# A change to a kernel

A Trainium2 kernel in Tile for eight cores. Each change is traced through the code before it is run; then its result is given, and at the end why.

## The inputs

From the reference program:

~~~python
D_MODEL = 1024
BATCH = 1
SEQ = 512
DEPTH = 2
CHUNK = 64
Q_BLOCK = 128
CONV_K = 4
EPS = 1e-6
GLA_HEADS = 4
GLA_DK = 64
GLA_DV = 128
GLA_QK = GLA_HEADS * GLA_DK
GLA_WIDTH = GLA_HEADS * GLA_DV
GLA_GATE_RANK = 16
GLA_GATE_TEMP = 16.0
DIFF_HEADS = 4
DIFF_DH = 64
DIFF_DV = 2 * DIFF_DH
DIFF_QK = DIFF_HEADS * 2 * DIFF_DH
DIFF_WIDTH = DIFF_HEADS * DIFF_DV
MIX_WIDTH = GLA_WIDTH + DIFF_WIDTH
GLA_CONV_WIDTH = 2 * GLA_QK + GLA_WIDTH
SPLIT_SIZES = (GLA_QK, GLA_QK, GLA_WIDTH, GLA_GATE_RANK, GLA_WIDTH,
               DIFF_QK, DIFF_QK, DIFF_WIDTH, DIFF_WIDTH)
IN_WIDTH = 2 * GLA_QK + 2 * GLA_WIDTH + GLA_GATE_RANK + 2 * DIFF_QK + 2 * DIFF_WIDTH
DEPTH_2 = 1
CHUNK_2 = 128
A_WIDTH = D_MODEL
A_HEADS = 8
A_HEAD_DIM = A_WIDTH // A_HEADS
B_WIDTH = D_MODEL
B_GROUPS = 16
B_GROUP_DIM = B_WIDTH // B_GROUPS
CONV_WIDTH = 3
D_FF = ((8 * D_MODEL // 3 + 127) // 128) * 128
N_IN = 2 * A_WIDTH + 3 * B_WIDTH + 2 * D_MODEL
_drawn_inputs = setup_float32
def setup_float32(seed=0):
    out = dict(first_inputs(seed))
    for name, value in second_inputs(seed + 1).items():
        if name != "x":
            out[name + "_2"] = value
    return out
def setup_float32(seed=0):
    import zlib
    import numpy as np
    out = dict(_drawn_inputs(seed))
    spreads = {}
    factors = {'norm_g': 7.128,
     'w_gk': 3.165,
     'b_gk': 8.0,
     'gla_norm_g': 8.0,
     'qn_g': 8.0,
     'kn_g': 8.0,
     'lam_q1': 5.909,
     'lam_k1': 4.574,
     'lam_q2': 4.798,
     'lam_k2': 6.183,
     'diff_norm_g': 8.0,
     'sgu_norm_2': 200.0,
     'sgu_b_2': 200.0,
     'ffn2_norm_2': 83.912,
     'ffn1_norm_2': 8.0,
     'ffn1_w_in_2': 2.867,
     'ffn1_w_out_2': 2.875,
     'mix_norm_2': 5.925}
    for name, (base, spread) in spreads.items():
        noise = np.random.default_rng([zlib.crc32(name.encode()), seed]).standard_normal(out[name].shape)
        drawn = base * np.exp(spread * noise) if base else spread * noise
        out[name] = __import__('jax').numpy.asarray(drawn.astype(out[name].dtype))
    for name, factor in factors.items():
        out[name] = (out[name] * factor).astype(out[name].dtype)
    return out
def setup_inputs():
    return {k: jnp.asarray(v).astype(jnp.bfloat16) for k, v in setup_float32(0).items()}
~~~

## The kernel

This version passes the check below. Parts that the changes do not touch are left out, as marked.

~~~python
import math
import concourse.bass as bass
from concourse import mybir
from concourse.masks import make_identity
AF = mybir.ActivationFunctionType
ALU = mybir.AluOpType
AX = mybir.AxisListType
F32, BF, F16 = mybir.dt.float32, mybir.dt.bfloat16, mybir.dt.float16
G8 = [list(range(8))]
ALL = ("core_a", "core_b", "hbm")
T = 512
SC1 = 1.0 / 16.0
H = 256
# ... lines 14 to 35 left out
class Ev:
    def __init__(self):
        self.t = None
class Sched:
    def __init__(self, slots, w=0.12, wp=0.12, we=0.12):
        self.free = {}
        self.w, self.wp, self.we = w, wp, we
        self.slots = {k: [0.0] * n for k, n in slots.items()}
# ... lines 44 to 56 left out
    def pick(self, chains):
        best = None
        for c in chains:
            op = c[4]
            t = c[3]
            if isinstance(op, Ev):
# ... lines 63 to 69 left out
            else:
                eng, dur, fn, acq, rel = op
                st = max(t, self.free.get("PE" if eng == "PB" else eng, 0.0))
                if any(len(self.slots[a]) < acq.count(a) for a in acq):
                    continue
                for a in acq:
                    st = max(st, sorted(self.slots[a])[acq.count(a) - 1])
                c2 = (st + (self.wp if eng == "PB" else self.we if eng == "PE" else self.w) * c[0], c[0], c[1], c, st)
# ... lines 78 to 80 left out
    def run(self, stop=None, until=None):
        drain = False
        while self.chains:
# ... lines 84 to 98 left out
            if isinstance(op, Ev) or len(op) == 2:
# ... lines 100 to 111 left out
def O(eng, dur, fn, acq=None, rel=None):
    return (eng, dur, fn, acq or "", rel or "")
def kernel(tc, ins, outs):
    nc = tc.nc
    out = outs[0]
    PE, ACT, DVE, POOL, SP = nc.tensor, nc.scalar, nc.vector, nc.gpsimd, nc.sync
    ET = mybir.EngineType
    SET_LE = "natural_log_exp_and_others"
    with tc.sbuf_pool(name="sb", bufs=1) as pool, tc.psum_pool(name="ps", bufs=1) as pp, tc.manual_schedule(
        engines={ET.Activation, ET.SP, ET.PE, ET.DVE, ET.Pool}
    ):
        uid = [0]
        def sb(shape, dt=F32, tag=None, bufs=1):
            uid[0] += 1
            nm = f"{tag or 't'}_{uid[0]}"
# ... lines 127 to 135 left out
        def psB(shape=(128, 512), dt=F32):
            uid[0] += 1
            return pp.tile(list(shape), dt, name=f"pb{uid[0]}", tag="B", bufs=3)
# ... lines 139 to 143 left out
        def xchg(*items):
            with tc.collective(replica_groups=G8, shared_outs=[o for o, _, _ in items], sems=len(items)) as cc:
# ... lines 146 to 149 left out
                for n, (o, _, _) in enumerate(items):
                    cc.wait_inc(cc.sems[n], incs[n], acquire=[o])
        x_tok = sb([128, 4, 1024], BF, tag="xtok")
        def load_x(c):
            SP.dma_start(
# ... lines 155 to 158 left out
        SP.dma_start(out=rowsC[:], in_=ins["c"][0].rearrange("(k p) -> k p", p=128))
# ... lines 160 to 165 left out
        def load_ada(l, j):
            SP.dma_start(
# ... lines 168 to 173 left out
        def load_win(l, a=0, b=5):
# ... lines 175 to 181 left out
            for c0, n, off in offs[a:b]:
                SP.dma_start(
# ... lines 184 to 196 left out
        idb = sb([128, 128], BF)
        make_identity(nc, idb[:])
        id16 = sb([128, 128], F16)
        DVE.tensor_copy(id16[:], idb[:])
        ones_b = sb([128, 128], BF)
        DVE.memset(ones_b[:], 1.0)
# ... lines 203 to 223 left out
        upad = [sb([128, T + 3], F16) for _ in range(2)]
# ... lines 225 to 229 left out
        pc0 = psB([128, 16], BF)
        PE.transpose(pc0[:, 0:8], rowsC[:], idb[0:8, 0:8])
# ... lines 232 to 235 left out
        def sigm(dst, src, scale=-1.0):
            ACT.activation(dst, src, AF.Exp, scale=scale)
            ACT.activation(dst, dst, AF.Ln, bias=1.0)
            ACT.activation(dst, dst, AF.Exp, scale=-1.0)
# ... lines 240 to 247 left out
        def xtr(g, k2s):
            for k2 in k2s:
                pX = psA([128, 2, H], BF)
                for u in range(2):
                    k = 2 * k2 + u
                    for c in range(2):
                        PE.transpose(
                            pX[:, u, 128 * c : 128 * c + 128], x_tok[:, 2 * g + c, 128 * k : 128 * k + 128], idb[:]
                        )
                dst = xall[:, 2 * k2 : 2 * k2 + 2, H * g : H * g + H]
                if k2 % 2:
                    ACT.activation(dst, pX[:], AF.Copy)
# ... lines 260 to 267 left out
        pA = psB([128, 16], BF)
        PE.transpose(pA[:, 0:8], rowsA[:], idb[0:8, 0:8])
# ... lines 270 to 275 left out
        def ada(l, j):
            pm = psB([128, 2])
# ... lines 278 to 295 left out
        def c_ada(lj):
            for l, j in lj:
                pm = [None]
                def mm():
                    pm[0] = psB([128, 2])
                    for k in range(8):
                        PE.matmul(pm[0][:], wada[l][:, k, j, :], cv[:, k, :], start=(k == 0), stop=(k == 7))
                yield O("PE", 0.45, mm, "B")
                yield O("DVE", 0.07, lambda: DVE.tensor_copy(adat[:], pm[0][:]), None, "B")
# ... lines 305 to 330 left out
                    yield O("DVE", 0.07, lambda: DVE.tensor_copy(sh16[:, l : l + 1], mod[:, l, 0:1]))
        ada(0, 1)
        gsall = sb([128, 8, 1], F32)
        shall = [sb([128, 8, 1], F16) for _ in range(2)]
# ... lines 335 to 341 left out
        for half in range(2):
            cs = slice(64 * half, 64 * half + 64)
            SP.dma_start(out=rowsB[20:22, cs], in_=ins["qn_g"][:, :])
            SP.dma_start(out=rowsB[22:24, cs], in_=ins["kn_g"][:, :])
        SP.dma_start(out=rowsB[16:18, :], in_=ins["gla_norm_g"][:, :])
        SP.dma_start(out=rowsB[18:20, :], in_=ins["diff_norm_g"][:, :])
        for i, nm in enumerate(["lam_q1", "lam_k1", "lam_q2", "lam_k2"]):
            SP.dma_start(out=rowsB[26 + 2 * i : 28 + 2 * i, 0:64], in_=ins[nm][:, :])
        cw = ins["conv_w"]
        wgk = sb([16, 2, 128], BF)
        def load_wgk():
            for l in range(2):
                SP.dma_start(
# ... lines 355 to 357 left out
                SP.dma_start(out=rowsB[8 * l + 4 : 8 * l + 8, :], in_=cw[l, :, bass.ds(hd * 128 + 512, 128)])
            for half in range(2):
                cs = slice(64 * half, 64 * half + 64)
                SP.dma_start(out=rowsB[24:26, cs], in_=ins["b_gk"][:, bass.ds(hd * 64, 64)])
                SP.dma_start(
                    out=wgk[:, :, cs], in_=ins["w_gk"][:, :, bass.ds(hd * 64, 64)].rearrange("l r c -> r l c")
                )
            for i, nm in enumerate(["ffn1_norm_2", "mix_norm_2", "ffn2_norm_2"]):
                SP.dma_start(out=rowsB[34 + i : 35 + i, :], in_=ins[nm][:, :])
            SP.dma_start(out=rowsB[37:38, :], in_=ins["final_norm_2"][:].unsqueeze(0))
# ... lines 368 to 372 left out
        wo = [sb([128, 8, 128], BF) for _ in range(2)]
        def load_wo(l):
            SP.dma_start(out=wo[l][:], in_=ins["w_out"][l].rearrange("(k p) c -> p k c", p=128))
        xo = sb([128, 4, 128], BF)
        SP.dma_start(out=xo[:], in_=ins["x"][0, :, bass.ds(pid * 128, 128)].rearrange("(c p) d -> p c d", p=128))
# ... lines 378 to 391 left out
        def params():
            pC = psB([128, NB], BF)
            PE.transpose(pC[:], rowsB[:], idb[0:NB, 0:NB])
            DVE.tensor_copy(colB[:], pC[:])
        def c_par_gla(ev):
            yield O("DVE", 0.14, lambda: DVE.tensor_scalar(nwgk[:], wgk[:], -1.0, None, op0=ALU.mult))
            yield O("DVE", 0.07, lambda: DVE.tensor_scalar(nbgk[:], colB[:, 24:26], -1.0, None, op0=ALU.mult))
            def dg(l, j):
# ... lines 400 to 405 left out
                return O(
                    "ACT",
                    0.3,
                    lambda: ACT.activation(diag[:, l, j, :], id16[:], AF.Copy, scale=colB[:, 8 * l + j : 8 * l + j + 1]),
# ... lines 410 to 413 left out
            yield O("DVE", 0.07, lambda: DVE.tensor_scalar(gcol8[:], colB[:, 16:18], 0.125, None, op0=ALU.mult))
        def c_par_gla2():
            for j in range(8):
                yield O(
                    "ACT", 0.3, lambda: ACT.activation(diag[:, 1, j, :], id16[:], AF.Copy, scale=colB[:, 8 + j : 9 + j])
# ... lines 419 to 433 left out
        def c_par_diff2(ev):
# ... lines 435 to 448 left out
            def mm():
                pL[0] = psB([128, 4])
                PE.matmul(pL[0][:], ones_f[0:64, :], lamp[:], start=True, stop=True)
# ... lines 452 to 475 left out
        def scale_hi(t):
            cs = slice(128 * t, 128 * t + 128)
            for k in range(8):
                if t == 2:
                    ACT.activation(whi[:, k, cs], win[0][:, k, cs], AF.Copy, scale=gsall[:, k, :])
# ... lines 481 to 494 left out
        pss0 = psB()
        tmp = [sb([128, T], F32, tag="mz", bufs=4) for _ in range(4)]
        bias = sb([128, 4], F32, tag="bias", bufs=2)
        bias_ps = psB([128, 4])
        rB = None
        for t in range(2):
# ... lines 501 to 509 left out
            if t == 0:
                for k in range(8):
                    PE.matmul(pss0[:], ones_b[:], sqx[:, k, :], start=(k == 0), stop=(k == 7))
                ln0 = sb([128, T], F32, tag="w5")
                ACT.activation(ln0[:], pss0[:], AF.Ln, scale=1.0 / 1024.0, bias=cst[:, 2:3])
                rB = sb([128, T], F32, tag="rB0")
                ACT.activation(rB[:], ln0[:], AF.Exp, scale=-0.5)
# ... lines 517 to 528 left out
        def late0(S, evt):
# ... lines 530 to 534 left out
                    def mm():
                        if q == 0:
                            p[0] = psA()
                        for k in (2 * q, 2 * q + 1):
                            PE.matmul(
                                p[0][:],
                                whi[:, k, 128 * t : 128 * t + 128],
                                xall[:, k, :],
                                start=(k == 0),
                                stop=(k == 7),
                            )
                    yield O("PE", 0.53, mm, "A" if q == 0 else None)
                e = yield O("DVE", 0.6, lambda: DVE.tensor_tensor(tmp[t][:], p[0][:], rB[:], op=ALU.mult), None, "A")
                evt[t][0].t = evt[t][1].t = e
            def misc():
                yield from c_ada([(0, 2), (1, 1), (1, 0), (1, 2)])
            def xt():
                p = [None]
                def mm():
                    p[0] = psB([128, 512], BF)
                    for c in range(4):
                        PE.transpose(p[0][:, 128 * c : 128 * c + 128], xo[:, c, :], idb[:])
                yield O("PE", 0.45, mm, "B")
                yield O("ACT", 0.6, lambda: ACT.activation(xT0[:], p[0][:], AF.Copy), None, "B")
# ... lines 559 to 562 left out
        def c_sigm(buf, prio=0):
            yield O("ACT", 0.52, lambda: ACT.activation(buf, buf, AF.Exp, scale=-1.0))
            yield O("ACT", 0.52, lambda: ACT.activation(buf, buf, AF.Ln, bias=1.0))
            yield O("ACT", 0.52, lambda: ACT.activation(buf, buf, AF.Exp, scale=-1.0))
        def c_tail(po, zt, zbias, zs, gcol, osc, og, evo, evz, evdone, ts):
            sq, zsg, ln = ts
            yield evo
            yield O("ACT", 0.3, lambda: ACT.activation(sq[:], po[0], AF.Square, scale=osc))
            p = [None]
            def mm():
                p[0] = psB([128, H])
                PE.matmul(p[0][:], ones_b[:], sq[:], start=True, stop=True)
            yield O("PE", 0.2, mm, "B")
            yield evz
            yield O("DVE", 0.4, lambda: DVE.scalar_tensor_tensor(zsg[:], zt, zbias, zs, op0=ALU.add, op1=ALU.mult))
# ... lines 578 to 582 left out
            yield O(
                "ACT",
                0.36,
                lambda: ACT.activation(ln[:], p[0][:], AF.Ln, scale=1.0 / 128.0, bias=cst[:, 2:3]),
# ... lines 587 to 589 left out
            yield O("ACT", 0.31, lambda: ACT.activation(ln[:], ln[:], AF.Exp, scale=-0.5))
            t = yield O("DVE", 0.34, lambda: DVE.tensor_tensor(og, ln[:], zsg[:], op=ALU.mult))
# ... lines 592 to 604 left out
        def arm_tiles():
# ... lines 606 to 611 left out
            d["s16"] = [sb([64, 4, 128], F16, tag="gS16", bufs=2) for _ in range(2)]
            d["rc"] = [sb([128, 2], F32, tag="drc", bufs=2) for _ in range(2)]
            d["D"] = [sb([128, 2, 128], F16, tag="dD", bufs=2) for _ in range(2)]
            d["aT"] = [sb([128, 4, 128], F16, tag="daT", bufs=2) for _ in range(2)]
            d["ts"] = [(tmpf("sq", dt=BF), tmpf("w0"), tmpf("w1")) for _ in range(2)]
            d["po"] = psP([128, 2, H])
            DVE.memset(d["po"][0:1, 0, 0:1], 0.0)
            d["b2"] = [sb([128, 1], F32) for _ in range(2)]
            return d
        def c_sigm(buf):
            yield O("ACT", 0.52, lambda: ACT.activation(buf, buf, AF.Exp, scale=-1.0))
            yield O("ACT", 0.52, lambda: ACT.activation(buf, buf, AF.Ln, bias=1.0))
            yield O("ACT", 0.52, lambda: ACT.activation(buf, buf, AF.Exp, scale=-1.0))
        def c_z(h, tmp, bias, evt, evz):
# ... lines 626 to 632 left out
            yield O("ACT", 0.31, lambda: ACT.activation(z, z, AF.Exp, scale=-1.0))
            yield O("ACT", 0.31, lambda: ACT.activation(z, z, AF.Ln, bias=1.0))
            evz.t = yield O("ACT", 0.31, lambda: ACT.activation(z, z, AF.Exp, scale=-1.0))
        def gla(S, ctx, l, tmp, bias, og, tl, pr):
            evt = [[Ev(), Ev()] for _ in range(4)]
            evc, evdf, evkv, evo, evz, evd = [[Ev(), Ev()] for _ in range(6)]
# ... lines 639 to 642 left out
            def g_gate(h):
# ... lines 644 to 646 left out
                    "DVE", 0.2, lambda: DVE.tensor_scalar(gl[:, hs_], tmp[2][0:16, hs_], bias[0:16, 2:3], None, op0=ALU.add)
                )
                py = [None]
                def mm():
                    py[0] = psA([128, H])
                    PE.matmul(py[0][:], nwgk[:, l, :], gl[:, hs_], start=True, stop=True)
# ... lines 653 to 681 left out
                evdf[h].t = yield O(
                    "ACT", 0.31, lambda: ACT.activation(df[64:128, hs_], df[64:128, hs_], AF.Exp, scale=1.0 / 16.0)
                )
                yield O(
                    "ACT", 0.1, lambda: ACT.activation(avA[0:64, n4], cs3[0:64, n4, 63], AF.Exp, scale=-1.0 / 16.0)
                )
            def g_conv(h):
# ... lines 689 to 701 left out
                def mm():
                    p[0] = psA([128, 2, H])
                    for t in range(2):
                        for j in range(4):
                            PE.matmul(
                                p[0][:, t, :],
                                diag[:, l, 4 * t + j, :],
                                upad[t][:, j + H * h : j + H * h + H],
                                start=(j == 0),
                                stop=(j == 3),
                            )
                yield O("PE", 1.2, mm, "A")
                s = sg[:, h, :].rearrange("p (t c) -> p t c", t=2)
                yield O("DVE", 0.6, lambda: DVE.tensor_scalar(s, p[0][:], -44.0, None, op0=ALU.max))
                yield from c_sigm(sg[:, h, :])
                evc[h].t = yield O(
                    "DVE", 0.6, lambda: DVE.tensor_tensor(qvA[:, :, hs_], p[0][:], s, op=ALU.mult), None, "A"
                )
            def g_kv(h):
# ... lines 721 to 729 left out
                def tr():
                    pT[0] = psB([128, 2, 192], F16)
# ... lines 732 to 739 left out
                    "DVE", 0.28, lambda: DVE.tensor_copy(kvA[:, 2 * h : 2 * h + 2, :], pT[0][:]), None, "B"
                )
            def g_states(h):
# ... lines 743 to 746 left out
                def um():
                    for _ in range(2):
                        pu.append(psB([64, 2, 128]))
# ... lines 750 to 760 left out
                def rd(n):
                    yield evs[h][n]
                    g = 4 * h + n
                    yield O("ACT", 0.2, lambda: ACT.activation(S16[:, n, :], Sst[:, g, :], AF.Copy))
# ... lines 765 to 790 left out
            evs = [[Ev() for _ in range(4)] for _ in range(2)]
            ctx.update(evt=evt, evd=evd)
            evpar = Ev()
# ... lines 794 to 821 left out
        def diff(S, ctx, l, tmp, bias, og, tl, pr):
            evt = [[Ev(), Ev()] for _ in range(4)]
            evq2, evqk, evv, evz, evo, evd = [[Ev(), Ev()] for _ in range(6)]
# ... lines 825 to 831 left out
                    yield O("DVE", 0.07, lambda: DVE.tensor_tensor(b2[:], bias[:, 0:1], gqk[:, l : l + 1], op=ALU.mult))
# ... lines 833 to 839 left out
            def g_norm(h):
# ... lines 841 to 857 left out
                def mm():
                    p[0] = psB()
                    PE.matmul(p[0][:], (blk if l else blkf)[:], sq, start=True, stop=True)
                yield O("PE", 0.43 if l else 1.7, mm, "B")
                yield O(
                    "ACT",
                    0.57,
                    lambda: ACT.activation(rr[:], p[0][:], AF.Ln, scale=1.0 / 64.0, bias=cst[:, 2:3]),
# ... lines 866 to 868 left out
                yield O("ACT", 0.52, lambda: ACT.activation(rr[:], rr[:], AF.Exp, scale=-0.5))
                yield evq2[h]
                dst = qk1[:, :, hs_] if l else rr3
                yield O("DVE", 0.36, lambda: DVE.tensor_tensor(dst[:, 0, :], t2[:, hs_], rr3[:, 0, :], op=ALU.mult))
# ... lines 873 to 879 left out
                if l == 0:
                    yield O("ACT", 0.55, lambda: ACT.activation(qk0[:, 0, :, hs_], rr3, AF.Copy))
# ... lines 882 to 887 left out
            def g_v(h):
# ... lines 889 to 891 left out
                    "DVE", 0.25, lambda: DVE.tensor_scalar(v16[:, hs_], tmp[2][:, hs_], bias[:, 2:3], None, op0=ALU.add)
                )
                pT = [None]
                def tr():
                    pT[0] = psB([128, 2, 128], F16)
# ... lines 897 to 900 left out
                    "DVE", 0.2, lambda: DVE.tensor_copy(vTs[l][:, 2 * h : 2 * h + 2, :], pT[0][:]), None, "B"
# ... lines 902 to 912 left out
                def mm():
                    ps[0] = psA()
                    pr = [(qk1[ms, 0, qs], qk1[ms, 1, 0:n])]
                    if l == 0:
                        pr = [(qk0[ms, a, 0, qs], qk0[ms, b, 1, 0:n]) for a, b in ((0, 0), (1, 0), (0, 1))]
                    for z, (a, b) in enumerate(pr):
                        PE.matmul(ps[0][:, 0:n], a, b, start=(z == 0), stop=(z == len(pr) - 1))
                    PE.matmul(ps[0][:, n - 64 : n], arow[:], nrow[:], start=False, stop=True, skip_group_check=True)
# ... lines 921 to 942 left out
            def g_av(i, evp):
# ... lines 944 to 950 left out
                    "DVE", 0.08, lambda: DVE.tensor_tensor(rc[:, 1:2], rc[:, 1:2], nlam[:, l : l + 1], op=ALU.mult)
# ... lines 952 to 957 left out
                def mm():
                    pa[0] = psB([128, 4, 128])
                    for j in range(i + 1):
                        for m in range(2):
                            PE.matmul(
                                pa[0][:, j, :],
                                prA[i][m][:, 128 * j : 128 * j + 128],
                                D[:, m, :],
                                start=(m == 0),
                                stop=(m == 1),
                            )
# ... lines 969 to 1002 left out
            evp = [[Ev(), Ev()] for _ in range(4)]
            evgq, evnl = Ev(), Ev()
# ... lines 1005 to 1026 left out
        def ffn_pieces(i):
            w = ins[f"ffn{i+1}_w_in_2"][0]
            w2 = ins[f"ffn{i+1}_w_out_2"][0]
            def p1(kh, gu):
                d = fw1[i][:, 4 * kh : 4 * kh + 4, 352 * gu : 352 * gu + 352]
                return d, lambda: SP.dma_start(
# ... lines 1033 to 1037 left out
            def p2(k):
                if k < 2:
                    return fw2[i][:, k, :], lambda: SP.dma_start(out=fw2[i][:, k, :], in_=w2[128 * k : 128 * k + 128, :])
                return fw2[i][0:96, 2, :], lambda: SP.dma_start(out=fw2[i][0:96, 2, :], in_=w2[256:352, :])
            return [p1(kh, gu) for kh in range(2) for gu in range(2)] + [p2(k) for k in range(3)]
        def load_wm(j):
            SP.dma_start(
# ... lines 1045 to 1048 left out
        def c_send(h, x32, gcol, D, prio, extra=()):
            xs = tmpf("xs", dt=F16)
            D["evx"], D["evs"] = Ev(), Ev()
            yield O("DVE", 0.26, lambda: DVE.tensor_scalar(xs[:], x32[:], gcol, None, op0=ALU.mult))
            sq = tmpf("sqx", dt=BF)
            r = sb([1, H], F32, tag="ssr", bufs=2)
            def ssq():
                p = [None]
                def mm():
                    p[0] = psB([1, H])
                    PE.matmul(p[0][:], ones_b[:, 0:1], sq[:], start=True, stop=True)
                yield O("PE", 0.15, mm, "B")
                yield O("ACT", 0.33, lambda: ACT.activation(r[:], p[0][:], AF.Copy), None, "B")
            yield O("ACT", 0.31, lambda: ACT.activation(sq[:], x32[:], AF.Square))
            yield from ssq()
# ... lines 1064 to 1069 left out
        def c_norm(D, sc, epscol):
            D["evr"] = Ev()
            yield D["evx"]
            p = [None]
            def mm():
                p[0] = psB([128, H])
                PE.matmul(p[0][:], ones_f[0:8, :], D["ss"][:], start=True, stop=True)
# ... lines 1077 to 1079 left out
            yield O(
                "ACT",
                0.36,
                lambda: ACT.activation(
                    r[:], p[0][:], AF.Ln, scale=sc * sc / 1024.0, bias=cst[:, epscol : epscol + 1]
# ... lines 1085 to 1088 left out
            D["evr"].t = yield O("ACT", 0.31, lambda: ACT.activation(r[:], r[:], AF.Exp, scale=-0.5))
        def c_wout(l, h, oa, xold, gcol, X, D, sc, epscol, prio):
            p = [None]
            def mm():
                p[0] = psA([128, H])
                for k in range(8):
                    PE.matmul(p[0][:], wo[l][:, k, :], oa[:, k, :], start=(k == 0), stop=(k == 7))
# ... lines 1096 to 1106 left out
            yield from c_send(h, xn, gcol, D, prio, extra)
        def then_norm(g, D, sc, epscol):
            yield from g
            yield from c_norm(D, sc, epscol)
        def send_ops(l, oa, xold, gcol, xn, bufs, e):
# ... lines 1112 to 1114 left out
                def mm():
                    if q == 0:
                        p[0] = psA([128, H])
                    for k in range(4 * q, 4 * q + 4):
                        PE.matmul(p[0][:], wo[l][:, k, :], oa[:, k, :], start=(k == 0), stop=(k == 7))
# ... lines 1120 to 1128 left out
            yield O("DVE", 0.26, lambda: DVE.tensor_scalar(xs[:], xn[:], gcol, None, op0=ALU.mult))
            p2 = [None]
            def mm2():
                p2[0] = psB([1, H])
                PE.matmul(p2[0][:], ones_b[:, 0:1], sq[:], start=True, stop=True)
            yield O("PE", 0.15, mm2, "B")
            e.t = yield O("ACT", 0.33, lambda: ACT.activation(r[:], p2[0][:], AF.Copy), None, "B")
        def send_bufs():
            return tmpf("xs", dt=F16), tmpf("sqx", dt=BF), sb([1, H], F32, tag="ssr", bufs=2)
        def send(D, bufs, *extra):
            xs, _, r = bufs
# ... lines 1140 to 1142 left out
            D["evx"] = Ev()
# ... lines 1144 to 1149 left out
        def embed(S, prio, t, l, *args):
            e = Ev()
            S.add(prio, send_ops(l, V["o"], *args, V["bufs"], e), t)
            return e
        X = [tmpf("xT", bufs=4) for _ in range(2)]
# ... lines 1155 to 1157 left out
        rb1 = [tmpf("rB", bufs=3) for _ in range(2)]
        def project(S, ctx, h, prio, t0):
            evr = Ev()
            if h == 0:
                ctx["evb"] = Ev()
            def norm():
                p = [None]
                def mm():
                    p[0] = psB([128, H])
                    PE.matmul(p[0][:], ones_f[0:8, :], D1[h]["ss"][:], start=True, stop=True)
                yield O("PE", 0.43, mm, "B")
                r = rb1[h]
                yield O(
                    "ACT",
                    0.36,
                    lambda: ACT.activation(
                        r[:], p[0][:], AF.Ln, scale=SC1 * SC1 / 1024.0, bias=cst[:, 0:1]
# ... lines 1175 to 1178 left out
                evr.t = yield O("ACT", 0.31, lambda: ACT.activation(r[:], r[:], AF.Exp, scale=-0.5))
            def bias_():
                bp = [None]
                def mm():
                    bp[0] = psB([128, 4])
                    for u in range(4):
                        for k in range(8):
                            PE.matmul(
                                bp[0][:, u : u + 1],
                                win[1][:, k, 128 * u : 128 * u + 128],
                                shall[1][:, k, :],
                                start=(k == 0),
                                stop=(k == 7),
                            )
# ... lines 1193 to 1198 left out
                        def mm():
                            if u == 0 and q == 0:
                                p[0] = psA([128, 2, H])
                            t = 2 * t2 + u
                            for k in range(4 * q, 4 * q + 4):
                                PE.matmul(
                                    p[0][:, u, :],
                                    win[1][:, k, 128 * t : 128 * t + 128],
                                    D1[h]["hs"][:, k, :],
                                    start=(k == 0),
                                    stop=(k == 7),
                                )
# ... lines 1211 to 1230 left out
        XN = [[None, None] for _ in range(4)]
        DN = [[dict(), dict()] for _ in range(4)]
        XN[0][0] = tmpf("xT", bufs=4)
        og = [sb([128, H], F16, tag="og", bufs=2) for _ in range(2)]
# ... lines 1235 to 1264 left out
        hid0 = sb([128, 2, 3, H], BF, tag="Vb")
        mgt = sb([128, 2, 2, H], F32, tag="W0")
        rbA = tmpf("rB", bufs=3)
        def first_in(S, prio, t0):
            evr = Ev()
            evh = [Ev() for _ in range(3)]
            def norm():
                p = [None]
                def mm():
                    p[0] = psB([128, H])
                    PE.matmul(p[0][:], ones_f[0:8, :], DN[0][0]["ss"][:], start=True, stop=True)
                yield O("PE", 0.43, mm, "B")
                yield O(
                    "ACT",
                    0.36,
                    lambda: ACT.activation(rbA[:], p[0][:], AF.Ln, scale=SC2 * SC2 / 1024.0, bias=cst[:, 1:2]),
# ... lines 1281 to 1283 left out
                evr.t = yield O("ACT", 0.31, lambda: ACT.activation(rbA[:], rbA[:], AF.Exp, scale=-0.5))
            def main(t):
                m = sizes[t]
                evu = Ev()
# ... lines 1288 to 1290 left out
                        def mm():
                            if gu == 0 and q == 0:
                                p[0] = psA([128, 2, H])
                            c0 = 352 * gu + 128 * t
                            for k in range(4 * q, 4 * q + 4):
                                PE.matmul(
                                    p[0][0:m, gu, :],
                                    fw1[0][:, k, c0 : c0 + m],
                                    DN[0][0]["hs"][:, k, :],
                                    start=(k == 0),
                                    stop=(k == 7),
                                )
# ... lines 1303 to 1307 left out
                yield evh[t]
                yield O("NOP", 0.0, lambda: None, None, "A")
            def tail(t, p, evu):
                m = sizes[t]
                yield evr
                if t == 2:
                    yield evh[0]
                g1, c = mgt[0:m, t % 2, 0, :], mgt[0:m, t % 2, 1, :]
                rb = rbA[0:m, :]
                yield O("DVE", 0.34, lambda: DVE.tensor_tensor(g1, p[0][0:m, 0, :], rb, op=ALU.mult), "M")
                yield O("DVE", 0.2, lambda: DVE.tensor_scalar(c, g1, -44.0, None, op0=ALU.max))
                yield O("ACT", 0.31, lambda: ACT.activation(c, c, AF.Exp, scale=-1.0))
                yield O("ACT", 0.31, lambda: ACT.activation(c, c, AF.Ln, bias=1.0))
                yield O("DVE", 0.34, lambda: DVE.tensor_tensor(g1, g1, rb, op=ALU.mult))
                yield O("ACT", 0.31, lambda: ACT.activation(c, c, AF.Exp, scale=-1.0))
                yield O("DVE", 0.34, lambda: DVE.tensor_tensor(g1, g1, c, op=ALU.mult))
                yield evu
                evh[t].t = yield O(
                    "DVE",
                    0.34,
                    lambda: DVE.tensor_tensor(hid0[0:m, 0, t, :], p[0][0:m, 1, :], g1, op=ALU.mult),
# ... lines 1329 to 1343 left out
        for _, f in ffn_pieces(0)[:4]:
# ... lines 1345 to 1349 left out
        for _, f in ffn_pieces(0)[4:]:
# ... lines 1351 to 1363 left out
        for i, nm in enumerate(["w_proj_a_2", "w_proj_b_2", "w_out_2"]):
            SP.dma_start(out=wpr[i], in_=ins[nm][0].rearrange("(k p) c -> p k c", p=128))
        ws_q = sb([128, 128], BF)
        SP.dma_start(out=ws_q[:], in_=ins["sgu_w_2"][0, 0])
        brow = sb([1, 128], BF)
        SP.dma_start(out=brow[:], in_=ins["sgu_b_2"][0])
        gsgu = sb([1, 128], BF)
        SP.dma_start(out=gsgu[:], in_=ins["sgu_norm_2"][0:1, bass.ds(pid * 128, 128)])
        cw2 = sb([3, 128], BF)
        SP.dma_start(out=cw2[:], in_=ins["conv_w_2"][0])
# ... lines 1374 to 1383 left out
        colC = sb([128, 4], F32)
        diag2 = sb([128, 3, 128], BF)
        tpad = sb([128, T + 2], BF)
        def c_mixpar():
            p = {}
            def mm():
                p["w"] = psB([128, 128], BF)
                PE.transpose(p["w"][:], ws_q[:], idb[:])
            def mm2():
                p["g"] = psB([128, 128])
                PE.matmul(p["g"][:], ones_b[0:1, :], gsgu[:], start=True, stop=True)
            def mm3():
                p["c"] = psB([128, 4], BF)
                PE.transpose(p["c"][:, 0:3], cw2[:], idb[0:3, 0:3])
            yield O("PE", 0.1, mm, "B")
            yield O("DVE", 0.13, lambda: DVE.tensor_copy(wsT[:], p["w"][:]), None, "B")
            yield O("PE", 0.1, mm2, "B")
            yield O("DVE", 0.2, lambda: DVE.tensor_copy(gB[:], p["g"][:]), None, "B")
            yield O("PE", 0.1, mm3, "B")
            yield O("DVE", 0.07, lambda: DVE.tensor_copy(colC[:, 0:3], p["c"][:, 0:3]), None, "B")
            for j in range(3):
                yield O(
                    "DVE",
                    0.17,
                    lambda: DVE.tensor_scalar(diag2[:, j, :], idb[:], colC[:, j : j + 1], None, op0=ALU.mult),
                )
            yield O("DVE", 0.02, lambda: DVE.memset(tpad[:, 0:1], 0.0))
            yield O("DVE", 0.02, lambda: DVE.memset(tpad[:, T + 1 : T + 2], 0.0))
        S = Sched({"A": 4, "B": 3, "P": 1, "Z": 4, "W": 2}, 0.05, 0.3, 0.0)
        def wait_key(d, key):
            yield (d, key)
        def c_ffn(i, h, Xo, Xn, Din, after):
            if not (i == 0 and h == 0):
                yield from wait_key(Din, "evx")
                yield Din["evx"]
            if len(ios) <= i:
                ffn_bufs()
            hid = hids[i][:, h]
            evh = [Ev() for _ in range(3)]
            def tailt(t, p, evu):
                m = sizes[t]
                yield from wait_key(Din, "evr")
                yield Din["evr"]
                rb = Din["rb"]
                z = sb([128, 2, H], F32, tag="mz", bufs=4)
                g1, c = z[0:m, 0, :], z[0:m, 1, :]
                yield O("DVE", 0.34, lambda: DVE.tensor_tensor(g1, p[0][0:m, 0, :], rb[0:m, :], op=ALU.mult), "Z")
                yield O("DVE", 0.2, lambda: DVE.tensor_scalar(c, g1, -44.0, None, op0=ALU.max))
                yield O("ACT", 0.31, lambda: ACT.activation(c, c, AF.Exp, scale=-1.0))
                yield O("ACT", 0.31, lambda: ACT.activation(c, c, AF.Ln, bias=1.0))
                yield O("DVE", 0.34, lambda: DVE.tensor_tensor(g1, g1, rb[0:m, :], op=ALU.mult))
                yield O("ACT", 0.31, lambda: ACT.activation(c, c, AF.Exp, scale=-1.0))
                yield O("DVE", 0.34, lambda: DVE.tensor_tensor(g1, g1, c, op=ALU.mult))
                yield evu
                evh[t].t = yield O(
                    "DVE",
                    0.34,
                    lambda: DVE.tensor_tensor(hid[0:m, t, :], p[0][0:m, 1, :], g1, op=ALU.mult),
                    None,
                    "ZA",
                )
            for t in range(3) if i or h else ():
                m = sizes[t]
                p = [None]
                for gu in range(2):
                    def mm():
                        if gu == 0:
                            p[0] = psA([128, 2, H])
                        c0 = 352 * gu + 128 * t
                        for k in range(8):
                            PE.matmul(
                                p[0][0:m, gu, :],
                                fw1[i][:, k, c0 : c0 + m],
                                Din["hs"][:, k, :],
                                start=(k == 0),
                                stop=(k == 7),
                            )
                    e = yield O("PB", 1.1, mm, "A" if gu == 0 else None)
                    if gu == 0:
                        evu = Ev()
# ... lines 1464 to 1472 stand in the diff
                dst = part[:, 2 * s2 : 2 * s2 + 2, :]
                if s2 % 2:
                    evp[s2].t = yield O("ACT", 0.48, lambda: ACT.activation(dst, p[0][:], AF.Copy), None, "A")
                else:
                    evp[s2].t = yield O("DVE", 0.6, lambda: DVE.tensor_copy(dst, p[0][:]), None, "A")
            for s2 in range(4):
                p = [None]
                def mm():
                    p[0] = psA([128, 2, H])
                    for u in range(2):
                        s = 2 * s2 + u
                        for t in range(3):
                            m = sizes[t]
                            PE.matmul(
                                p[0][:, u, :],
                                fw2[i][0:m, t, 128 * s : 128 * s + 128],
                                hid[0:m, t, :],
                                start=(t == 0),
                                stop=(t == 2),
                            )
                yield O("PB", 0.78, mm, "A")
                S.add(h + 4 * i, evac(s2, p), S.free["PE"])
# ... lines 1495 to 1500 stand in the diff
                p[0] = psP([128, H])
                for s in range(8):
                    PE.matmul(p[0][:], idb[:], red[:, s, :], start=(s == 0), stop=(s == 7))
            yield O("PE", 1.05, idm, "P")
            xn = tmpf("xT", bufs=4)
            Xn[h] = xn
            yield O(
                "DVE",
                0.4,
                lambda: DVE.scalar_tensor_tensor(xn[:], p[0][:], 0.5, Xo[h][:], op0=ALU.mult, op1=ALU.add),
                None,
                "P",
            )
            yield from after(h, xn)
        def send_after(gcol, Dn):
            def f(h, xn):
# ... lines 1517 to 1522 stand in the diff
                hids.append(sb([128, 2, 3, H], BF, tag="Vb"))
            ios.append((sb([128, 2, 8, H], BF, tag="xtok"), sb([128, 2, 8, H], BF, tag="hsq")))
        S.add(
            2, then_norm(c_wout(1, 1, oB, X[1][:], g2[:, 0:1], XN[0], DN[0][1], SC2, 1, 1), DN[0][1], SC2, 1), 0.0
        )
        S.add(1, c_mixpar(), 6.0)
        for h in range(2):
            S.add(h, c_ffn(0, h, XN[0], XN[1], DN[0][h], send_after(g2[:, 1:2], DN[1])), 1.2 + 2.0 * h)
        M = [dict(evt=Ev(), evya=Ev(), evyb=Ev(), evb=Ev(), evg=Ev()) for _ in range(2)]
        def bc2(t):
            return t[:].unsqueeze(1).to_broadcast([128, 2, H])
        def c_mixer(h):
            Din, m_ = DN[1][h], M[h]
            yield from wait_key(Din, "evx")
            yield Din["evx"]
            def pair(js, out):
                for u, j in enumerate(js):
                    def mm():
                        if u == 0:
                            out.append(psA([128, len(js), H]))
                        for k in range(8):
                            PE.matmul(
                                out[0][:, u, :], wm[:, k, j, :], Din["hs"][:, k, :], start=(k == 0), stop=(k == 7)
                            )
                    yield O("PB", 1.1, mm, "A" if u == 0 else None)
            def t_vu(p):
                yield from wait_key(Din, "evr")
                yield Din["evr"]
                z = sb([128, 2, H], F32, tag="mz", bufs=4)
                yield O(
                    "DVE", 0.6, lambda: DVE.tensor_tensor(z[:], p[0][:], bc2(Din["rb"]), op=ALU.mult), "Z", "A"
                )
                q = sb([128, 2, H], F32, tag=f"w{2+h}")
                yield O("ACT", 0.52, lambda: ACT.activation(q[:], z[:], AF.Square))
                yield O(
                    "DVE",
                    0.66,
                    lambda: DVE.scalar_tensor_tensor(q[:], q[:], 1.0 / GC, z[:], op0=ALU.add, op1=ALU.mult),
                )
                yield O("DVE", 0.34, lambda: DVE.tensor_scalar(q[:], q[:], -44.0 / GS, None, op0=ALU.max))
                yield O("ACT", 0.52, lambda: ACT.activation(q[:], q[:], AF.Exp, scale=-GS))
                yield O("ACT", 0.52, lambda: ACT.activation(q[:], q[:], AF.Ln, bias=1.0))
                yield O("ACT", 0.52, lambda: ACT.activation(q[:], q[:], AF.Exp, scale=-1.0))
                vu = sb([128, 2, H], F16, tag="gqv", bufs=2)
                yield O("DVE", 0.6, lambda: DVE.tensor_tensor(vu[:], z[:], q[:], op=ALU.mult), None, "Z")
                pv = [None]
                def tr():
                    pv[0] = psB([128, 2, 128], F16)
                    for c in range(2):
                        PE.transpose(pv[0][:, c, :], vu[:, 0, 128 * c : 128 * c + 128], id16[:])
                yield O("PE", 0.15, tr, "B")
                vT = sb([128, 2, 128], F16, tag="vT2", bufs=2)
                yield O("DVE", 0.2, lambda: DVE.tensor_copy(vT[:], pv[0][:]), None, "B")
                ssv = sb([128, 2], F32, tag="ssv", bufs=2)
                junk = sb([128, 128], F32, tag="junk")
                def sqs():
                    for c in range(2):
                        ACT.activation(junk[:], vT[:, c, :], AF.Square, accum_out=ssv[:, c : c + 1])
                yield O("ACT", 0.6, sqs)
                ssva = sb([128, 8, 2], F32, tag="ssva", bufs=2)
                yield O("X", 1.6, lambda: xchg((ssva[:], ssv[:], GA)))
                s = sb([128, 2], F32, tag="svs", bufs=2)
                yield O(
                    "DVE",
                    0.08,
                    lambda: DVE.tensor_reduce(s[:], ssva[:].rearrange("p r c -> p c r"), axis=AX.X, op=ALU.add),
                )
                yield O(
                    "ACT", 0.1, lambda: ACT.activation(s[:], s[:], AF.Ln, scale=1.0 / 1024.0, bias=cst[:, 2:3])
                )
                yield O("ACT", 0.1, lambda: ACT.activation(s[:], s[:], AF.Exp, scale=-0.5))
                vs = sb([128, 2, 128], BF, tag="vs", bufs=2)
                def vsm():
                    for c in range(2):
                        DVE.scalar_tensor_tensor(
                            vs[:, c, :], vT[:, c, :], s[:, c : c + 1], gB[:], op0=ALU.mult, op1=ALU.mult
                        )
                yield O("DVE", 0.4, vsm)
                pm = [None]
                def sg():
                    pm[0] = psB([128, H])
                    for c in range(2):
                        csl = slice(128 * c, 128 * c + 128)
                        PE.matmul(pm[0][:, csl], vs[:, c, :], wsT[:], start=True, stop=False)
                        PE.matmul(pm[0][:, csl], ones_b[0:1, :], brow[:], start=False, stop=True)
# ... lines 1608 to 1610 left out
                    "DVE", 0.34, lambda: DVE.tensor_tensor(ya[:], pm[0][:], vu[:, 1, :], op=ALU.mult), None, "B"
                )
                m_["ya"] = ya
            def t_cx(p):
                yield from wait_key(Din, "evr")
# ... lines 1616 to 1619 left out
                yield O("DVE", 0.34, lambda: DVE.tensor_tensor(c[:], p[0][:, 0, :], rb[:], op=ALU.mult), "W")
                yield O("DVE", 0.34, lambda: DVE.tensor_tensor(t[:], p[0][:, 1, :], rb[:], op=ALU.mult), None, "A")
# ... lines 1622 to 1628 left out
            def t_b(p):
                yield from wait_key(Din, "evr")
# ... lines 1631 to 1634 left out
                    "DVE", 0.34, lambda: DVE.tensor_tensor(b[:], p[0][:, 0, :], Din["rb"][:], op=ALU.mult), None, "A"
                )
            def t_g(p):
                yield from wait_key(Din, "evr")
# ... lines 1639 to 1642 left out
                    "DVE", 0.6, lambda: DVE.tensor_tensor(g[:], p[0][:], bc2(Din["rb"]), op=ALU.mult), None, "A"
                )
                yield O("DVE", 0.34, lambda: DVE.tensor_scalar(g[:], g[:], -44.0, None, op0=ALU.max))
                yield from c_sigm(g[:])
# ... lines 1647 to 1650 left out
            for js, f in order:
                p = []
                yield from pair(js, p)
                S.add(2 + h + (1 if f in (t_b, t_g) else 0), f(p), S.free["PE"])
        def c_conv(h):
# ... lines 1656 to 1659 left out
            def mm():
                p[0] = psB([128, H])
                for j in range(3):
                    PE.matmul(
                        p[0][:], diag2[:, j, :], tpad[:, H * h + j : H * h + j + H], start=(j == 0), stop=(j == 2)
                    )
            yield m_["evb"]
            yield O("PE", 0.35, mm, "B")
            yb = tmpf("yb", dt=BF)
            m_["yb"] = yb
            m_["evyb"].t = yield O(
                "DVE", 0.34, lambda: DVE.tensor_tensor(yb[:], p[0][:], m_["b"][:], op=ALU.mult), None, "B"
            )
        def c_merge(h):
            m_ = M[h]
            yield m_["evya"]
            yield m_["evyb"]
            g = {}
            def ex():
                g["a"], g["b"] = new_hs(BF), new_hs(BF)
                xchg((g["a"][:], m_["ya"][:], GA), (g["b"][:], m_["yb"][:], GA))
            yield O("X", 4.2, ex)
            p = [None]
            def mm():
                p[0] = psA([128, 2, H])
                for u, nm in enumerate("ab"):
                    for k in range(8):
                        PE.matmul(p[0][:, u, :], wpr[u][:, k, :], g[nm][:, k, :], start=(k == 0), stop=(k == 7))
            yield O("PE", 2.05, mm, "A")
            yield m_["evg"]
            mm_ = sb([128, 2, H], F32, tag="mz", bufs=4)
            yield O("DVE", 0.6, lambda: DVE.tensor_tensor(mm_[:], p[0][:], m_["g"][:], op=ALU.mult), "Z", "A")
            mg = tmpf("mgx", dt=BF)
            yield O("DVE", 0.34, lambda: DVE.tensor_tensor(mg[:], mm_[:, 0, :], mm_[:, 1, :], op=ALU.add), None, "Z")
            def ex2():
                g["m"] = new_hs(BF)
                xchg((g["m"][:], mg[:], GA))
            yield O("X", 2.6, ex2)
            def mo():
                p[0] = psA([128, H])
                for k in range(8):
                    PE.matmul(p[0][:], wpr[2][:, k, :], g["m"][:, k, :], start=(k == 0), stop=(k == 7))
            yield O("PE", 1.05, mo, "A")
            xn = tmpf("xT", bufs=4)
            XN[2][h] = xn
            yield O("DVE", 0.34, lambda: DVE.tensor_tensor(xn[:], p[0][:], XN[1][h][:], op=ALU.add), None, "A")
            yield from send_after(g2[:, 2:3], DN[2])(h, xn)
        for h in range(2):
            S.add(2 + h, c_mixer(h))
            S.add(2 + h, c_conv(h))
            S.add(2 + h, c_merge(h))
        def c_load():
            yield from wait_key(DN[0][1], "evr")
            yield DN[0][1]["evr"]
            for d, f in ffn_pieces(1):
                def g():
                    DVE.memset(d[0:1, ..., 0:1], 0.0)
                    f()
                yield O("DVE", 0.05, g)
                yield O("NOP2", 2.5, lambda: None)
        S.add(3, c_load())
        def fin(h, xf):
            sq = tmpf("sqx", dt=BF)
            gx = tmpf("ya", dt=BF)
            yield O("DVE", 0.2, lambda: DVE.tensor_scalar(gx[:], xf[:], colB[:, 37:38], None, op0=ALU.mult))
            yield O("ACT", 0.31, lambda: ACT.activation(sq[:], xf[:], AF.Square))
            p = {}
            def mm():
                p["f"] = psB([128, H], BF)
                for c in range(2):
                    PE.transpose(p["f"][:, 128 * c : 128 * c + 128], gx[:, 128 * c : 128 * c + 128], idb[:])
            def m2():
                p["s"] = psB([128, 2])
                for c in range(2):
                    PE.matmul(
                        p["s"][:, c : c + 1], sq[:, 128 * c : 128 * c + 128], ones_b[:, 0:1], start=True, stop=True
                    )
            yield O("PE", 0.15, mm, "B")
            yield O("PE", 0.1, m2, "B")
            pay = tmpf("yb", dt=BF)
            yield O("DVE", 0.2, lambda: DVE.tensor_copy(pay[:], p["f"][:]), None, "B")
            fp = sb([128, 2], F32, tag="ssv", bufs=2)
            yield O("DVE", 0.07, lambda: DVE.tensor_copy(fp[:], p["s"][:]), None, "B")
            def ex():
                p["fin"] = new_hs(BF)
# ... lines 1745 to 1750 stand in the diff
                0.08,
                lambda: DVE.tensor_reduce(s[:], p["fs"][:].rearrange("p r c -> p c r"), axis=AX.X, op=ALU.add),
            )
            yield O("ACT", 0.1, lambda: ACT.activation(s[:], s[:], AF.Ln, scale=1.0 / 1024.0, bias=cst[:, 2:3]))
            yield O("ACT", 0.1, lambda: ACT.activation(s[:], s[:], AF.Exp, scale=-0.5))
            oo = sb([128, 2, 8, 128], BF, tag=("wlo", "gsg")[h])
            def st(c):
# ... lines 1758 to 1771 stand in the diff
~~~

## The check

Each version is built for the chip and then run in the instruction-level simulator with its race detector on. The run must end, and the outputs must be finite and agree with the reference within bounds. A version can fail by a data race, a semaphore race, a deadlock, NaN or inf, wrong values, a read of memory that it has not written, or a refusal by the build. The simulator fills memory that was never written with NaN and refuses most reads of bytes that still belong to an earlier tile. Tile gives a tile its slot at its first write; tiles of one tag take their slots in the order in which the code first writes them, while other ready work may be reordered; a deadlock over slots is found when the kernel is built.

## Change 1, to the kernel above

~~~diff
--- before.py
+++ after.py
@@ -1464,9 +1464,13 @@
                         S.add(h + 4 * i, tailt(t, p, evu), e)
                     else:
                         evu.t = e
+            if i == 1 and h == 1:
+                yield from c_warm(8)
             if i or h:
                 for e in evh:
                     yield e
+            if i == 1 and h == 1:
+                evlast.t = evh[2].t
             part = ios[i][0][:, h]
             evp = [Ev() for _ in range(4)]
             def evac(s2, p):
@@ -1495,6 +1499,8 @@
             for e in evp:
                 yield e
             red = ios[i][1][:, h]
+            if i == 1 and h == 1:
+                yield from c_warm(12)
             yield O("X", 2.4, lambda: xchg((red[:], part[:], A2A)))
             p = [None]
             def idm():
@@ -1517,6 +1523,13 @@
                 yield from c_send(h, xn, gcol, Dn[h], h)
                 yield from c_norm(Dn[h], SC2, 1)
             return f
+        def c_warm(n):
+            def mm():
+                d = psB([128, H])
+                for _ in range(n):
+                    PE.matmul(d[:], idb[:], hid0[:, 0, 0, :], start=True, stop=True)
+            yield O("PE", 0.15 * n, mm, "B", "B")
+        evlast = Ev()
         hids, ios = [hid0], []
         def ffn_bufs():
             if ios:
@@ -1745,6 +1758,8 @@
                 p["fs"] = sb([128, 8, 2], F32, tag="ssva", bufs=2)
                 xchg((p["fs"][:], fp[:], GA), (p["fin"][:], pay[:], GA))
             yield O("X", 2.6, ex)
+            if h == 0:
+                yield evlast
             s = sb([128, 2], F32, tag="svs", bufs=2)
             yield O(
                 "DVE",
@@ -1758,14 +1773,13 @@
                 def f():
                     r0 = 256 * h + 128 * c
                     src = p["fin"][:, :, 128 * c : 128 * c + 128]
-                    if c == 0:
-                        DVE.tensor_scalar(oo[:, c], src, s[:, c : c + 1], None, op0=ALU.mult)
-                    else:
-                        ACT.activation(oo[:, c], src, AF.Copy, scale=s[:, c : c + 1])
-                    SP.dma_start(out=out[0, r0 : r0 + 128, :], in_=oo[:, c].rearrange("p r f -> p (r f)"))
+                    DVE.tensor_scalar(oo[:, c], src, s[:, c : c + 1], None, op0=ALU.mult)
+                    (SP, ACT)[c].dma_start(
+                        out=out[0, r0 : r0 + 128, :], in_=oo[:, c].rearrange("p r f -> p (r f)")
+                    )
                 return f
-            yield O("ACT", 1.0, st(1))
-            yield O("DVE", 0.6, st(0))
+            yield O("DVE", 0.45, st(0))
+            yield O("DVE", 0.45, st(1))
         for h in range(2):
             S.add(4 + h, c_ffn(1, h, XN[2], XN[3], DN[2][h], fin))
         S.run()
~~~

### Trace

**Step 1. The diff, hunk by hunk.**
- Hunk 1 (`c_ffn`, after the up-projection): for `i == 1 and h == 1` it adds `c_warm(8)` before the `evh` waits, and sets `evlast.t = evh[2].t` after them.
- Hunk 2 (before the A2A exchange): for the same `i` and `h` it adds `c_warm(12)`. It uses PSUM tag `B` and the tile `hid0`.
- Hunk 3: it defines `c_warm(n)`, with n matmuls into a new `psB([128, H])` from `idb` and `hid0[:, 0, 0, :]`, and scheduler slot "B" acquired and released in one op. It also creates `evlast`.
- Hunk 4 (`fin`): for `h == 0` there is a `yield evlast` after the exchange.
- Hunk 5 (`st`): both chunks are scaled on DVE. The output DMAs go from SP for c = 0 and from ACT for c = 1, and the order of the two ops is swapped.

**Step 2. Are the warm matmul's operands legal, and who wrote them?**
`PE.matmul(d[:], idb[:], hid0[:, 0, 0, :], start=True, stop=True)`: stationary [128,128] bf16, moving [128,256] bf16, output [128,256] fp32. That is 1024 bytes per partition, inside one 2 KiB bank. All operands start at partition 0. `idb` is filled by `make_identity` at the start.
`hid0[0:m, 0, t, :]` is written by `tail(t, ...)` in `first_in`. D_FF is ((2730 + 127) // 128) * 128 = 2816, and an eighth of that is 352. The `p2` pieces split it as 128, 128 and 96. The `fw2` pieces k < 2 fill 128 rows, so for t = 0 m is 128 and all 128 partitions of `hid0[:, 0, 0, :]` are written, under the same name. Written bytes are therefore not the problem; the lifetime of that tile is the next question.

**Step 3. PSUM tag B.**
`psB` has `bufs=3`, and `Sched` is built with `"B": 3`. `c_warm` acquires one B and releases it in the same op. No engine reads the tile. Its last accessor is the last warm matmul, so its slot becomes free after it, on PE itself. A later `psB` tile that takes the slot is also written first by PE, and the skill's PSUM page says matmuls complete in program order. Each of the n matmuls has `start=True` and overwrites the same columns, so accumulation bits do not matter. This place closes on the one-op acquire and release, `"B", "B"`.

**Step 4. Is `hid0` still a live tile when `c_warm` reads it?**
`hid0 = sb([128, 2, 3, H], BF, tag="Vb")`. The signature is `def sb(shape, dt=F32, tag=None, bufs=1)`, and this call passes no `bufs`, so tag `Vb` has one slot.
`hids, ios = [hid0], []`. `c_ffn` runs `if len(ios) <= i: ffn_bufs()`.
- First call, i = 0: `ios` is empty, so `if ios:` is false and only `ios.append(...)` runs. `hids` stays `[hid0]`.
- Second call, i = 1: `len(ios)` is 1, so `if ios:` is true and `hids.append(sb([128, 2, 3, H], BF, tag="Vb"))` runs. `hids[1]` is a second tile with the same tag and also no `bufs`.

So `hid0` and `hids[1]` share one slot. The slot goes to `hids[1]` at its first write, which must come after every access of `hid0`. Before the change the last accessors of `hid0` are the `fw2[0]` matmuls of FFN 0, which read `hid[0:m, t, :]` with `hid = hids[0][:, h]`. Those all lie before FFN 1, so the handover works.

`c_warm` reads `hid0` by its own name, not through `hids[i]`, and it is called only for `i == 1 and h == 1`.

**Step 5. The order by hand around FFN 1.**
First trip, `c_ffn(1, 0)`: its up-projections run on PE, then `tailt` on DVE writes `hid[0:m, t, :]`, where `hid = hids[1][:, 0]`. The first of these, from either half, is the first write of `hids[1]`, so it needs the `Vb` slot.

Then `c_ffn(1, 1)`: after its three up-projections it issues `c_warm(8)`, which reads `hid0`. Depending on the greedy scheduler, half 0's tail may already be issued by then. If it is, the slot is already needed before this read.

Is there a schedule in which all reads of `hid0` come before the first write of `hids[1]`? For `c_warm(8)` alone perhaps. For `c_warm(12)` there is none:
- `for e in evh: yield e` waits for the three tail writes into `hids[1][:, 1]` to be issued;
- the down-projection matmuls then read `hid[0:m, t, :]`, that is `hids[1][:, 1]`, on PE;
- `for e in evp: yield e` waits for the four evacuations to be issued;
- only then does `yield from c_warm(12)` issue its twelve matmuls on `hid0`.

The dependence chain is therefore:
1. the DVE write of `hids[1]` needs the `Vb` slot, so it waits for the release of `hid0`;
2. the release of `hid0` depends on all its accessors, the twelve warm matmuls included;
3. those matmuls stand on PE behind the down-projection matmuls, and matmuls start in program order;
4. the down-projection matmuls wait for the DVE write of `hids[1]`.

The chain closes on itself. Any reordering of other ready work leaves it intact, because points 1 and 4 are slot and data dependences, and point 3 follows from the `evh` and `evp` waits, which fix the written order, and from `tc.manual_schedule`, which keeps that order on PE.

**Step 6. Could the slot be wider than one?**
The body of `sb` (lines 127 to 135) is left out, as are other possible users of tag `Vb`. The two printed calls both leave `bufs` at 1, and the neighbouring tags that need more than one slot say so, such as `tag="mz", bufs=4`. On the printed lines the count is one.

**Step 7. `evlast`.**
`fin` for h = 0 yields `evlast`, whose `t` is set when `c_ffn(1, 1)` passes its `evh` waits. Half 0 holds no scheduler slot there: its "B" slots were released by the `pay` and `fp` copies. Half 1 does not wait for half 0's `fin` in the printed lines. `evh[2].t` is non-None after the loop. This wait only shapes emission order and adds no cycle of its own.

**Step 8. The output stage.**
`DVE.tensor_scalar(oo[:, c], src, s[:, c : c + 1], None, op0=ALU.mult)` now runs for both chunks, with an SBUF source [128, 8, 128] and a [128, 1] fp32 scalar, the same form chunk 0 had. `(SP, ACT)[c].dma_start` issues from the two queues that the skill's DMA page lists as HWDGE. The destinations are rows `r0` to `r0 + 127`, disjoint for c = 0 and 1. ACT now reads `oo[:, 1]` through a DMA after a DVE write, which is a tracked dependence. Nothing here fails.

**Step 9. Weighing.**
The only fault found is the late reads of `hid0` after its single `Vb` slot must pass to `hids[1]`. It holds on every schedule through `c_warm(12)`. Since slots are assigned at build, it should appear there as a cycle over slots, before the simulator could meet a stale read, which is the weaker alternative. The forecast is a deadlock.

Verdict before the run: it deadlocks (chance of passing: 5 in 100).

### Result

The version deadlocked.

~~~text
concourse.bass_interp.DeadlockException: Deadlock detected!
Tile Vb_372_2431 (needed by I-2501, InstTensorTensor from kernel.py::1441) is waiting for a slot of tag 'Vb' of pool 'sb' (bufs=1); all of that tag's slots are held by Vb_127_526.
If the tiles on a line above must be live at the same time, raise bufs= for their tag or give some of them another tag.
Core 0, ins I-2504, InstTensorTensor from kernel.py::1434 deadlocked waiting for instruction I-2501, InstTensorTensor from kernel.py::1441 to start in instruction I-2504
Core 0, ins I-2506, InstTensorTensor from kernel.py::1704 deadlocked waiting for instruction I-2504, InstTensorTensor from kernel.py::1434 to start in instruction I-2506
Core 0, ins I-2509, InstTensorTensor from kernel.py::1436 deadlocked waiting for instruction I-2504, InstTensorTensor from kernel.py::1434 to complete in instruction I-2509
Core 0, ins I-2509, InstTensorTensor from kernel.py::1436 deadlocked waiting for instruction I-2506, InstTensorTensor from kernel.py::1704 to start in instruction I-2509
Core 0, ins I-2518, InstTensorTensor from kernel.py::1706 deadlocked waiting for instruction I-2506, InstTensorTensor from kernel.py::1704 to complete in instruction I-2518
Core 0, ins I-2518, InstTensorTensor from kernel.py::1706 deadlocked waiting for instruction I-2509, InstTensorTensor from kernel.py::1436 to start in instruction I-2518
Core 0, ins I-2519, InstTensorTensor from kernel.py::1441 deadlocked waiting for instruction I-2509, InstTensorTensor from kernel.py::1436 to complete in instruction I-2519
Core 0, ins I-2519, InstTensorTensor from kernel.py::1441 deadlocked waiting for instruction I-2518, InstTensorTensor from kernel.py::1706 to start in instruction I-2519
Core 0, ins I-2523, InstRemoteDMABroadcastHostgenTriggerAnt from kernel.py::149 deadlocked waiting for instruction I-2518, InstTensorTensor from kernel.py::1706 to complete in instruction I-2523
Core 0, ins I-2524, InstRemoteWaitIn
~~~

## Trying a fix

Steps 4 and 5 found this. Vb_372_2431 is hids[1], whose first write, I-2501 at line 1441 in tailt, waits for the single slot held by Vb_127_526, hid0. The later I- lines queue behind it. The warm matmuls need a moving operand that outlives FFN 1.

~~~diff
--- before.py
+++ after.py
@@ -1528,5 +1528,5 @@
                 d = psB([128, H])
                 for _ in range(n):
-                    PE.matmul(d[:], idb[:], hid0[:, 0, 0, :], start=True, stop=True)
+                    PE.matmul(d[:], idb[:], tpad[:, 0:H], start=True, stop=True)
             yield O("PE", 0.15 * n, mm, "B", "B")
         evlast = Ev()
~~~

With no late read of hid0, its last accessors are FFN 0's matmuls and Vb can pass to hids[1]. tpad is untagged bf16, like idb, and c_conv(0) already reads the same columns 0:H, so they are written before FFN 1. The matmul keeps its shape and count, and no space is added. The remaining risk is a second fault hidden by the deadlock, in the delayed fin(0), the unread PSUM tiles or the output DMA on ACT. Chance of passing: 85 in 100.

The patched version passed the check.

The pass confirms that `tpad[:, 0:H]` was written and live at both warm-ups, and the risks the forecast listed did not appear; the patched version was not run on a chip. The forecast rests on left-out lines of `sb` and `t_cx` for the slot and the writes of `tpad`. The patch cures the fault and keeps every matmul's size and count; only the operand changes. No run tested the other hunks alone.

## Why change 1 failed

The deciding rule is that the one slot of a tag passes to the newer tile only after the older tile's last access, whatever name that access uses. It comes from the stated tile rule, and the message's `bufs=1` confirms the count. Before the change these lines were protected because, as printed, nothing read `hid0` after FFN 0's `fw2[0]` matmuls, so the slot was free in time.

On a chip. The build stops while the instructions are being ordered, so no program exists and nothing reaches a chip.

The trace in hindsight. Step 5 decided it, with the closed chain through `c_warm(12)`, and step 4 supplied the shared tag. Recounted: 2816 over 8 is 352, split 128, 128 and 96; tag `Vb` has two printed tiles and one slot. Step 6 rested on left-out lines of `sb`; the message's `bufs=1` settles it. Step 5 left open whether `c_warm(8)` alone would also close the cycle. The message points to yes: the merge multiply I-2506 stands behind I-2501 on DVE, and if it is half 1's, as the order of the halves suggests, the up-projections before `c_warm(8)` need its result (not run alone). Step 2 took m = 128 from the `p2` pieces, `sizes` being left out. The trace named no second fault, and the patched version showed none.

To carry over. When a change adds a late read of an old tile, find that tile's tag and `bufs`, and, where the tag has one slot, check that no newer tile of the tag must be written first for that read to be reached, whether through an engine's program order or through data dependences; such a read closes a slot cycle.
